# A change to a kernel

A Trainium2 kernel in Tile. Each change is traced through the code before it is run; then its result is given, and at the end why.

## The inputs

From the reference program:

~~~python
D_MODEL = 2048
BATCH = 1
SEQ = 256
DEPTH = 2
HEAD_DIM = 64
RWKV_HEADS = 16
NSA_HEADS = 16
D_RWKV = RWKV_HEADS * HEAD_DIM
D_NSA = NSA_HEADS * HEAD_DIM
D_MIX = D_RWKV + D_NSA
DECAY_LORA = 96
AAA_LORA = 96
MV_LORA = 64
GATE_LORA = 256
GN_EPS = 64e-5
NSA_KV_HEADS = 4
NSA_KV = NSA_KV_HEADS * HEAD_DIM
CMP_BLOCK = 32
CMP_STRIDE = 16
CMP_HIDDEN = 256
SEL_BLOCK = 64
N_SELECT = 8
WINDOW = 512
Q_BLOCK = 128
ROPE_THETA = 10000.0
NEG = -1e30
FORCE = 1e4
D_FF = 4 * D_MODEL
LN_EPS = 1e-5
DN_ALPHA = (2 * DEPTH) ** 0.25
DN_BETA = (8 * DEPTH) ** -0.25
RWKV_COLS = 3 * D_RWKV + DECAY_LORA + AAA_LORA + GATE_LORA
NSA_COLS = D_NSA + 6 * NSA_KV + 3 * NSA_HEADS
IN_COLS = RWKV_COLS + NSA_COLS
kernel_name = "hymba_rwkv7_nsa_deepnorm_adaln"
_drawn_inputs = setup_inputs
def setup_inputs(seed: int = 0) -> dict:
    key = jax.random.key(seed)
    keys = iter(jax.random.split(key, 40))
    nrm = lambda shape, s: jax.random.normal(next(keys), shape, jnp.float32) * s
    unif = lambda shape, lo, hi: jax.random.uniform(next(keys), shape, jnp.float32, lo, hi)
    L, D = DEPTH, D_MODEL
    return {
        "x": nrm((BATCH, SEQ, D), 1.0),
        "c": nrm((BATCH, D), 1.0),
        "w_ada": nrm((L, D, 6 * D), 0.2 * D ** -0.5),
        "b_ada": nrm((L, 6 * D), 0.02),
        "w_in": nrm((L, D, IN_COLS), D ** -0.5),
        "rwkv_mu": unif((L, RWKV_COLS), 0.0, 1.0),
        "rwkv_w0": unif((L, D_RWKV), -6.5, -1.5),
        "rwkv_w2": nrm((L, DECAY_LORA, D_RWKV), 0.5 * DECAY_LORA ** -0.5),
        "rwkv_a0": nrm((L, D_RWKV), 0.1),
        "rwkv_a2": nrm((L, AAA_LORA, D_RWKV), 0.5 * AAA_LORA ** -0.5),
        "rwkv_g2": nrm((L, GATE_LORA, D_RWKV), GATE_LORA ** -0.5),
        "rwkv_k_k": 0.85 + nrm((L, D_RWKV), 0.05),
        "rwkv_k_a": 1.0 + nrm((L, D_RWKV), 0.05),
        "rwkv_r_k": nrm((L, RWKV_HEADS, HEAD_DIM), 0.1),
        "rwkv_lnx_g": 1.0 + nrm((L, D_RWKV), 0.05),
        "rwkv_lnx_b": nrm((L, D_RWKV), 0.02),
        "rwkv_v0": nrm((L - 1, D_RWKV), 0.1),
        "rwkv_v1": nrm((L - 1, D_RWKV, MV_LORA), D_RWKV ** -0.5),
        "rwkv_v2": nrm((L - 1, MV_LORA, D_RWKV), 0.5 * MV_LORA ** -0.5),
        "nsa_cmp_pos": nrm((L, 2, CMP_BLOCK, HEAD_DIM), 0.1),
        "nsa_cmp_w1": nrm((L, 2, CMP_BLOCK * HEAD_DIM, CMP_HIDDEN), (CMP_BLOCK * HEAD_DIM) ** -0.5),
        "nsa_cmp_w2": nrm((L, 2, CMP_HIDDEN, HEAD_DIM), CMP_HIDDEN ** -0.5),
        "w_out": nrm((L, D_MIX, D), DN_BETA * D_MIX ** -0.5),
        "ln1_g": 1.0 + nrm((L, D), 0.05),
        "ln1_b": nrm((L, D), 0.02),
        "mlp_w1": nrm((L, D, D_FF), D ** -0.5),
        "mlp_w2": nrm((L, D_FF, D), DN_BETA * D_FF ** -0.5),
        "ln2_g": 1.0 + nrm((L, D), 0.05),
        "ln2_b": nrm((L, D), 0.02),
    }
def setup_inputs(seed=0):
    import zlib
    import numpy as np
    out = dict(_drawn_inputs(seed))
    spreads = {}
    factors = {'rwkv_w2': 8.0,
     'rwkv_a0': 6.341,
     'rwkv_k_k': 6.233,
     'rwkv_k_a': 5.112,
     'rwkv_lnx_g': 5.844,
     'rwkv_lnx_b': 8.0,
     'rwkv_v0': 8.0,
     'nsa_cmp_pos': 5.565}
    for name, (base, spread) in spreads.items():
        noise = np.random.default_rng([zlib.crc32(name.encode()), seed]).standard_normal(out[name].shape)
        drawn = base * np.exp(spread * noise) if base else spread * noise
        out[name] = __import__('jax').numpy.asarray(drawn.astype(out[name].dtype))
    for name, factor in factors.items():
        out[name] = (out[name] * factor).astype(out[name].dtype)
    return out
~~~

## The kernel

This version passes the check below. Parts that the changes do not touch are left out, as marked.

~~~python
import math
from contextlib import ExitStack
import numpy as np
import concourse.bacc as bacc
import concourse.bass as bass
import concourse.tile as tile
from concourse import mybir
from concourse.bass_utils import run_bass_kernel_spmd
FT = mybir.dt.float32
FR = mybir.dt.float32r
I32 = mybir.dt.int32
AF = mybir.ActivationFunctionType
OP = mybir.AluOpType
PSUM = bass.MemoryType.PSUM
D, T, NL, FF = 2048, 256, 2, 8192
ALPHA = float((2 * NL) ** 0.25)
LN_EPS, GN_EPS = 1e-5, 64e-5
NEG = -1e30
NC_CMP = 15
LAM = -0.5 * math.exp(-0.5)
PAIRS = [(4 * (2 * (j // 4)) + j % 4, 4 * (2 * (j // 4) + 1) + j % 4) for j in range(8)]
VOFF, _o = {}, 0
# ... lines 23 to 26 left out
NV = _o
# ... lines 28 to 33 left out
NCST = _o
def constants():
    f = np.float32
    c = np.zeros((128, NCST), f)
    def put(n, v):
        o, w = COFF[n]
        c[:, o:o + w] = v
# ... lines 41 to 46 left out
    rot = np.zeros((128, 128), f)
# ... lines 48 to 54 left out
    put("cos", np.tile(np.cos(ang).T, (4, 1)))
    put("sin", np.tile(np.sin(ang).T, (4, 1)))
# ... lines 57 to 65 left out
    hi = (p[:, None] // 64 == np.arange(2)[None]).astype(f)
# ... lines 67 to 70 left out
def lay_out(a):
# ... lines 72 to 81 left out
    RW, NB = 3520, 3520 + 1024
# ... lines 83 to 87 left out
    rk = lambda p: list(range(p * 128, p * 128 + 128)) + list(range(1024 + p * 128, 1024 + p * 128 + 128))
# ... lines 89 to 99 left out
    def normal(w):
        l, k, n = w.shape
        return w.reshape(l, k // 1024, 8, 128, n // 128, 128).transpose(0, 4, 1, 3, 2, 5).reshape(l, -1, 128, 1024)
    def kout(w, g):
        l, k, n = w.shape
        return w.reshape(l, k // (128 * g), g, 128, n).transpose(0, 1, 3, 2, 4).reshape(l, -1, 128, g * n)
    win = [kout(w[..., :1024], 1), np.concatenate([kout(w[:1, :, 1024:1536], 2), normal(w[1:, :, 1024:1536])], 0),
           normal(w[..., 1536:3584]), kout(w[..., 3584:4096], 2), normal(w[..., 4096:])]
# ... lines 108 to 114 left out
    out["w2"] = np.concatenate([normal(w[:, g * 2048:(g + 1) * 2048]) for g in range(4)], 1)
    ch = lambda v: v.reshape(NL, -1, 128).transpose(0, 2, 1)
    vec = np.zeros((NL, 128, NV), f)
    def put(n, v, l=slice(None)):
        o, wd = VOFF[n]
        vec[l, :, o:o + wd] = v
# ... lines 121 to 123 left out
    put("mu", ch(mu))
    for n, s in (("w0", "w0"), ("a0", "a0"), ("kk", "k_k"), ("ka", "k_a"), ("rk", "r_k"), ("lg", "lnx_g"), ("lb", "lnx_b")):
        put(n, ch(a["rwkv_" + s].reshape(NL, -1)))
    put("v0", a["rwkv_v0"].reshape(8, 128).T, 1)
# ... lines 128 to 133 left out
    out["g2"] = np.ascontiguousarray(a["rwkv_g2"].reshape(NL, 2, 128, 8, 128).transpose(0, 3, 2, 1, 4)).reshape(NL, 8, 128, 256)
    out["v1"] = np.ascontiguousarray(a["rwkv_v1"].reshape(8, 128, 64).transpose(1, 0, 2)).reshape(128, 512)
    out["v2"] = np.ascontiguousarray(a["rwkv_v2"].reshape(64, 1024))
    out["cw1"] = np.ascontiguousarray(a["nsa_cmp_w1"].reshape(NL, 2, 4, 4, 128, 256).transpose(0, 1, 2, 4, 3, 5)).reshape(NL, 2, 4, 128, 1024)
    out["cw2"] = np.ascontiguousarray(a["nsa_cmp_w2"].reshape(NL, 2, 2, 128, 64).transpose(0, 3, 1, 2, 4)).reshape(NL, 128, 256)
    pos = a["nsa_cmp_pos"].reshape(NL, 2, 16, 2, 64).transpose(0, 4, 1, 3, 2).reshape(NL, 64, 64)
    out["pos"] = np.concatenate([pos, pos], 1)
    return {k: np.ascontiguousarray(v, dtype=f) for k, v in out.items()}
def tile_trunk(tc, ap, outT, dbg=None):
    nc = tc.nc
    V, A, G, PE, SY = nc.vector, nc.scalar, nc.gpsimd, nc.tensor, nc.sync
    with ExitStack() as ctx:
        sb = ctx.enter_context(tc.tile_pool(name="sb", bufs=1))
        psp = ctx.enter_context(tc.tile_pool(name="psp", bufs=1, space=PSUM))
        drp = ctx.enter_context(tc.tile_pool(name="drp", bufs=1, space=bass.MemoryType.DRAM))
        BUFS = {"S": 56, "wf": 3, "wh": 2, "wl": 2, "UR": 8, "TM": 8, "BK": 8, "SV": 2, "QB": 2, "ZV": 2, "Us": 2, "rk": 4, "sh": 2,
                "loa": 2, "loc": 1, "sm": 2, "PT": 2, "tya": 6, "tyc": 6, "tyn": 8, "acc": 2, "mxa": 2, "mxc": 2, "mxn": 2}
        def st(tag, shape, dt=FT, name=None):
            if dbg is not None:
                dbg.setdefault("_sz", {})
                dbg["_sz"][tag] = max(dbg["_sz"].get(tag, 0), int(np.prod(shape[1:])) * 4 * BUFS.get(tag, 1))
            return sb.tile(shape, dt, name=name or tag, tag=tag, bufs=BUFS.get(tag, 1))
        def slab(dt=FT, name="slab"):
            return st("S", [128, T], dt, name)
        def mx(th, shape, name="mx"):
            return psp.tile(shape, FT, name=name, tag="mx" + th, bufs=2)
        def accb(shape, name="acc", tag="acc"):
            return psp.tile(shape, FT, name=name, tag=tag, bufs=2)
        def tiny(th, n, dt=FT):
            return st("ty" + th, [128, n], dt)
        cst = st("cst", [128, NCST])
        SY.dma_start(cst, ap["cst"])
        cs = lambda n: cst[:, COFF[n][0]:COFF[n][0] + COFF[n][1]]
        ident = cs("ident")
        Dt = st("Dt", [128, 32, 32])
        G.memset(Dt, 0.0)
        ax_d = drp.tile([128, 16, T], FT, name="ax_d")
        v_d = [drp.tile([128, 8, T], FT, name=f"v_d{l}") for l in range(NL)]
        def mm(o, l, r, start=True, stop=True):
            PE.matmul(o, l, r, start=start, stop=stop, skip_group_check=True)
        def dump(name, t):
            if dbg and name in dbg:
                SY.dma_start(dbg[name], t)
        def split(hi_src, lo_src=None):
            hi, lo = slab(FR, "hi"), slab(FR, "lo")
            A.copy(hi, hi_src)
            V.tensor_sub(lo, lo_src if lo_src is not None else hi_src, hi.bitcast(FT))
            return hi, lo
        def unit(src):
            wf = st("wf", [128, 1024])
            SY.dma_start(wf, src)
            wh, wl = st("wh", [128, 1024], FR), st("wl", [128, 1024], FR)
            with tc.high_priority(1000000):
                A.copy(wh, wf)
                V.tensor_sub(wl, wf, wh.bitcast(FT))
            return wh, wl
        def mm3(o, w, x, first, last):
            (wh, wl), (xh, xl) = w, x
            mm(o, wh, xh, first, False)
            mm(o, wl, xh, False, False)
            mm(o, wh, xl, False, last)
        def block(src, u0, xs, evict):
            acc = accb([128, T])
            for u in range(2):
                wh, wl = unit(src[u0 + u])
                for k in range(8):
                    s = slice(k * 128, k * 128 + 128)
                    mm3(acc, (wh[:, s], wl[:, s]), xs[u * 8 + k], u + k == 0, u * 8 + k == 15)
            with tc.high_priority(500000):
                evict(acc)
        def kouter(src, u0, xs, evict, wide=False):
            accs = [accb([128, 2, T], tag=t) for t in ("acc", "acc", "mxc", "mxc", "mxa", "mxa")[:6 if wide else 4]]
            for kt in range(16):
                if wide and kt % 2 == 0:
                    wide(kt // 2)
                wh, wl = unit(src[u0 + kt])
                for b in range(8):
                    s = slice(b * 128, b * 128 + 128)
                    mm3(accs[b // 2][:, b % 2], (wh[:, s], wl[:, s]), xs(kt), kt == 0 and b % 2 == 0, kt == 15)
                if wide and kt % 2 == 1:
                    wh, wl = unit(src[u0 + 16 + kt // 2])
                    for k in (kt - 1, kt):
                        for b in range(4):
                            s = slice(k % 2 * 512 + b * 128, k % 2 * 512 + b * 128 + 128)
                            mm3(accs[4 + b // 2][:, b % 2], (wh[:, s], wl[:, s]), xs(k), k == 0 and b % 2 == 0, k == 15)
            with tc.high_priority(500000):
                for b in range(12 if wide else 8):
                    evict(b, accs[b // 2][:, b % 2])
        def rsqrt(y, v, t):
            V.tensor_scalar(y.bitcast(I32), v.bitcast(I32), -0.5, 1597463007.0, op0=OP.mult, op1=OP.add)
            for _ in range(3):
                V.tensor_mul(t, y, y)
                V.scalar_tensor_tensor(t, t, -0.5, v, op0=OP.mult, op1=OP.mult)
                V.scalar_tensor_tensor(y, t, 1.5, y, op0=OP.add, op1=OP.mult)
        def head_rsqrt(th, sq, ind, floor, eps):
            rows = mx(th, [2, T], "rows")
            mm(rows, ind, sq)
            rs = st("ex" + th, [2, T], name="rows")
            A.copy(rs, rows)
            tp = mx(th, [128, 2, 2], "tp")
            for i in range(2):
                PE.transpose(tp[:, i], rs[:, i * 128:i * 128 + 128], ident[0:2, 0:2])
            v, y, t = tiny(th, 4), tiny(th, 4), tiny(th, 4)
            if floor is not None:
                V.tensor_scalar(v, tp.rearrange("p a b -> p (a b)"), floor, None, op0=OP.max)
            else:
                V.tensor_scalar(v, tp.rearrange("p a b -> p (a b)"), eps, None, op0=OP.add)
            rsqrt(y, v, t)
# ... lines 242 to 253 left out
        def vc(l, n, i=None, w=1):
            o, wd = VOFF[n]
            return vecs[l][:, o:o + wd] if i is None else vecs[l][:, o + i:o + i + w]
        def cond_half(h):
            cb, th = st("SV", [128, 1024], name="cond"), st("QB", [128, 1024], name="condt")
            src = ap["c"]
            SY.dma_start(cb, bass.AP(tensor=src.tensor, offset=src.offset + h * 1024, ap=[[0, 128], [1, 1024]]))
            A.activation(th, cb, AF.Tanh, scale=0.5)
            V.scalar_tensor_tensor(cb, th, 1.0, cb, op0=OP.add, op1=OP.mult)
            return cb
        def ada(l, b, h, cb):
            wa = st("QB", [128, 1024], name="wa")
            SY.dma_start(wa, ap["wada"][l, b, :, h * 1024:h * 1024 + 1024])
            mod, half = mods[l]
            init = vc(l, "bada", b) if h == 0 else half[:, b:b + 1]
            dst = (half if h == 0 else mod)[:, b:b + 1]
            V.tensor_tensor_reduce(wa, wa, cb, 0.5, init, OP.mult, OP.add, dst)
        MODG = {n: i * 16 for i, n in enumerate(("sh_m", "sc_m", "gt_m", "sh_f", "sc_f", "gt_f"))}
        def md(l, n, i=0, w=16):
            return mods[l][0][:, MODG[n] + i:MODG[n] + i + w]
        cT, cTt = st("cT", [128, 16]), tiny("n", 16)
        SY.dma_start(cT, ap["cT"])
        A.activation(cTt, cT, AF.Tanh, scale=0.5)
        V.scalar_tensor_tensor(cT, cTt, 1.0, cT, op0=OP.add, op1=OP.mult)
        V.tensor_scalar(cT, cT, 0.5, None, op0=OP.mult)
        one_sc = st("osc0", [128, 16])
        hs = []
        def ada_pe(src, u0, dst, tags):
            gv = psp.tile([128, 512], FT, name="gv", tag=tags[0], bufs=2)
            n = 1024 // tags[2]
            for u in range(8 * n):
                w = st(tags[1], [128, 2 // n, 512], name="wap")
                SY.dma_start(w, src[u0 + u // n].rearrange("p (a b) -> p a b", a=2)[:, u % n * (2 // n):(u % n + 1) * (2 // n)])
                for k in range(2 // n):
                    kt = u * 2 // n + k
                    r = slice(kt % 4 * 32, kt % 4 * 32 + 32)
                    mm(gv[r], cT[:, kt:kt + 1].to_broadcast([128, 32]), w[:, k], kt < 4, kt >= 12)
            gs = st("hsb", [128, 512], name="gs")
            A.copy(gs, gv)
            gt = mx("n", [128, 4, 128], "gt")
            for i in range(4):
                PE.transpose(gt[:, i], gs[:, i * 128:i * 128 + 128], ident)
            V.tensor_reduce(dst, gt[:, :, 0:128:32], axis=mybir.AxisListType.X, op=OP.add)
        def first(g):
            m4 = tiny("n", 4)
            ada_pe(ap["wad0"], 8 * g, m4, ("mxn", "UR", 512))
            ks = slice(2 * g, 2 * g + 2)
            V.tensor_add(md(0, "sh_m")[:, ks], m4[:, 0:2], vc(0, "bada", MODG["sh_m"] + 2 * g, 2))
            V.tensor_add(md(0, "sc_m")[:, ks], m4[:, 2:4], vc(0, "bada", MODG["sc_m"] + 2 * g, 2))
            V.tensor_scalar(one_sc[:, ks], md(0, "sc_m")[:, ks], 1.0, None, op0=OP.add)
            for kt in (2 * g, 2 * g + 1):
                x = st("BK", [128, T], name="xin")
                SY.dma_start(x, ap["xT"][:, kt])
                hi, lo, h = slab(FR, "hhi"), slab(FR, "hlo"), st("sh", [128, T + 1], name="h")
                A.activation(hi, x, AF.Identity, bias=md(0, "sh_m", kt, 1), scale=one_sc[:, kt:kt + 1])
                V.tensor_scalar(h[:, :T], x, one_sc[:, kt:kt + 1], md(0, "sh_m", kt, 1), op0=OP.mult, op1=OP.add)
                V.tensor_sub(lo, h[:, :T], hi.bitcast(FT))
                hs.append((hi, lo))
        for l in range(NL):
            dv = st(f"dv", [128, 28 + 8 * 5], name="dv")
            omu, hw0, ha0, hka, omka, hv0 = dv[:, 0:28], dv[:, 28:36], dv[:, 36:44], dv[:, 44:52], dv[:, 52:60], dv[:, 60:68]
            V.tensor_scalar(omu, vc(l, "mu"), -1.0, 1.0, op0=OP.mult, op1=OP.add)
            for dst, n in ((hw0, "w0"), (ha0, "a0"), (hka, "ka"), (hv0, "v0")):
                V.tensor_scalar(dst, vc(l, n), 0.5, None, op0=OP.mult)
            V.tensor_scalar(omka, vc(l, "ka"), -0.5, 1.0, op0=OP.mult, op1=OP.add)
            win = ap["win"][l]
            def shifted(acc, b, dst):
                t = st("sh", [128, T + 1], name="sht")
                G.memset(t[:, 0:1], 0.0)
                A.mul(t[:, 1:T + 1], acc, vc(l, "mu", b))
                V.scalar_tensor_tensor(dst, acc, omu[:, b:b + 1], t[:, 0:T], op0=OP.mult, op1=OP.add)
            lora, vT, rkt = {}, [None] * 8, {}
            def ev0(b, acc):
                t = st(f"lx{b}", [128, T]) if b < 4 else slab(name="vT") if b < 12 else st("rk", [128, T])
                shifted(acc, b, t)
                if b < 4:
                    lora[b] = t
                elif b < 12:
                    vT[b - 4] = t
                else:
                    rkt[b - 12] = t
# ... lines 335 to 409 left out
                V.scalar_tensor_tensor(sq, r, vc(l, "rk", pi), kp, op0=OP.mult, op1=OP.mult)
# ... lines 411 to 443 left out
            def rwkv_b(H):
# ... lines 445 to 455 left out
                yield
                O1 = st("QB", [128, 32, 32], name="O1")
                V.transpose(O1.rearrange("p u t -> p t u"), Tt)
                for h in range(2):
                    for q in range(2):
                        r0 = h * 64 + q * 32
                        for p in range(4):
                            (A.copy if q == 0 else V.tensor_copy)(H["TM"][p][h][r0:r0 + 32, :, q * 32:q * 32 + 32],
                                                                 O1[r0:r0 + 32, p * 4:p * 4 + 4])
                O2 = st("QB", [128, 32, 32], name="O2")
                V.transpose(O2.rearrange("p u c -> p c u"), Tt.rearrange("p i c -> p c i"))
                for h in range(2):
                    q0, q1 = h * 64, h * 64 + 32
                    hp = mx("c", [128, 4, 4, 32], "hp")
                    for p in range(4):
                        for c in range(4):
                            mm(hp[q1:q1 + 32, p, c], H["TM"][p][h][q0:q0 + 32, c, 32:64], O2[q0:q0 + 32, p * 4 + c])
                    hsb = st("hsb", [128, 4, 4, 32], name="hsb")
                    A.copy(hsb[q1:q1 + 32], hp[q1:q1 + 32])
                    xp = mx("c", [128, 4, 4, 32], "xp")
                    for p in range(4):
                        for c in range(4):
                            mm(xp[q0:q0 + 32, p, c], hsb[q1:q1 + 32, p, c], H["TM"][p][h][q1:q1 + 32, c, 32:64])
                    for p in range(4):
                        A.mul(H["TM"][p][h][q0:q0 + 32, :, 32:64], xp[q0:q0 + 32, p], -1.0)
            def rwkv_c(H):
                SV = H["SV"]
                og = H["og"] = [slab(name="og") for _ in range(4)]
                Sc = st("Sc", [128, 4, 64])
                G.memset(Sc, 0.0)
                for h in range(2):
                    G.memset(SV[h][h * 64:h * 64 + 64, :, 0], 0.0)
                for c in range(4):
                    up = mx("c", [128, 4, 64], "up")
                    for p in range(4):
                        for h in range(2):
                            mm(up[h * 64:h * 64 + 64, p], H["UR"][p][h][:, c, 0:64], SV[h][:, p, c])
                    us = st("Us", [128, 4, 64])
                    A.copy(us, up)
                    zp = mx("c", [128, 4, 64], "zp")
                    for p in range(4):
                        for h in range(2):
                            mm(zp[h * 64:h * 64 + 64, p], H["TM"][p][h][:, c, 0:64], us[:, p])
                    ZV = [st(f"ZV", [128, 4, 64]) for _ in range(2)]
                    for h in range(2):
                        me, ot = slice(h * 64, h * 64 + 64), slice(64 - h * 64, 128 - h * 64)
                        G.tensor_copy(ZV[h][ot], SV[h][ot, :, c])
                        if h == 0:
                            A.mul(ZV[h][me], zp[me], -1.0)
                        else:
                            V.tensor_scalar(ZV[h][me], zp[me], -1.0, None, op0=OP.mult)
                    if c < 3:
                        sp = mx("c", [128, 4, 64], "sp")
                        for p in range(4):
                            for h in range(2):
                                mm(sp[h * 64:h * 64 + 64, p], H["BK"][p][h][:, c], ZV[h][:, p])
                        t = st("Us", [128, 4, 64], name="snew")
                        V.tensor_add(t, sp, Sc)
                        pc = H["PC"][:, :, c:c + 1].to_broadcast([128, 4, 64])
                        for h in range(2):
                            me = slice(h * 64, h * 64 + 64)
                            V.tensor_mul(SV[h][me, :, c + 1], t[me], pc[me])
                        G.tensor_mul(Sc, t, pc)
                    op = mx("c", [128, 4, 64], "op")
                    for p in range(4):
                        for h in range(2):
                            o = op[h * 64:h * 64 + 64, p]
                            mm(o, SV[h][:, p, c], H["UR"][p][h][:, c, 64:128], True, False)
                            mm(o, ZV[h][:, p], H["TM"][p][h][:, c, 64:128], False, True)
                    for p in range(4):
                        A.copy(og[p][:, c * 64:c * 64 + 64], op[:, p])
                    yield
            def rwkv_out(H, p, pi):
# ... lines 529 to 539 left out
                gp = mx("c", [128, T], "gp2")
                mm(gp, g2[:, 0:128], lora[2], True, False)
                mm(gp, g2[:, 128:256], lora[3], False, True)
                mix[pi] = H["bv"][p]
                V.tensor_mul(mix[pi], cen, gp)
            def half_in(half):
                H = {"UR": [[None] * 2 for _ in range(4)], "TM": [[None] * 2 for _ in range(4)], "BK": [[None] * 2 for _ in range(4)],
                     "bv": [None] * 4, "SV": [st("SV", [128, 4, 4, 64], name="SV") for _ in range(2)],
                     "PC": st("PC", [128, 4, 4])}
                for p in range(4):
                    pi = half * 4 + p
                    for i in range(2):
                        b = 12 + 2 * pi + i
                        block(win, 2 * b if half == 0 else 2 * (b + 12), hs, lambda acc: ev0(b, acc))
                        side()
                    rwkv_a(pi, p, rkt.pop(2 * pi), rkt.pop(2 * pi + 1), H)
                return H
            def half_out(half, H):
                yield from rwkv_b(H)
                yield
                yield from rwkv_c(H)
                for p in range(4):
                    rwkv_out(H, p, half * 4 + p)
                    yield
            queue = []
            def side(n=1):
                for _ in range(n):
                    while queue:
                        try:
                            next(queue[0])
                            break
                        except StopIteration:
                            queue.pop(0)
            queue.append(half_out(0, half_in(0)))
            def rope(acc, dst):
                x = st("n1", [128, T], name="rx")
                A.copy(x, acc)
                rp = mx("n", [128, T], "rp")
                mm(rp, cs("rot"), x)
                V.tensor_mul(x, x, cs("cos"))
                s = st("n2", [128, T], name="rsn")
                V.tensor_mul(s, rp, cs("sin"))
                V.tensor_add(dst, x, s)
            def mid_ada(g):
                m4 = tiny("n", 4)
                ada_pe(ap["wad1"], 8 * g, m4, ("acc", "wf", 1024))
                o = 32 + 4 * g
                V.tensor_add(mods[0][0][:, o:o + 4], m4, vc(0, "bada", o, 4))
            u = 40
            cin = [[None] * 2 for _ in range(2)]
            for kv in range(2):
                for gp in range(2):
                    t = slab(name="cin")
                    cin[kv][gp] = t
                    block(win, u, hs, (lambda acc, t=t: rope(acc, t)) if kv == 0 else (lambda acc, t=t: A.copy(t, acc)))
                    u += 2
                    side()
            pos = st("pos", [128, 2, 2, 16])
            SY.dma_start(pos, ap["pos"][l].rearrange("p (a b c) -> p a b c", a=2, b=2))
            cw2 = st("cw2", [128, 2, 2, 64])
            SY.dma_start(cw2, ap["cw2"][l].rearrange("p (a b c) -> p a b c", a=2, b=2))
            kcd = st("kcd", [128, 2, 16])
            vcb = st("vcb", [64, 2, 128])
            G.memset(vcb, 0.0)
            def compress(kv):
                kcp = st("QN", [128, 16, 4, NC_CMP], name="kcp")
                for g in range(4):
                    rows = slice((g % 2) * 64, (g % 2) * 64 + 64)
                    for jj in range(2):
                        src = cin[kv][g // 2]
                        s = bass.AP(tensor=src.tensor, offset=src[rows, jj:jj + 1].offset, ap=[[src.ap[0][0], 64], [2, 16], [16, NC_CMP]])
                        V.tensor_add(kcp[jj * 64:jj * 64 + 64, :, g], s, pos[rows, kv, jj, :, None].to_broadcast([64, 16, NC_CMP]))
                hid = mx("n", [128, 2, 64], "hid")
                for q in range(4):
                    w = st("wf", [128, 4, 256], name="cw1")
                    SY.dma_start(w, ap["cw1"][l, kv, q].rearrange("p (a b) -> p a b", a=4))
                    for j in range(4):
                        for b in range(2):
                            mm(hid[:, b, 0:60], w[:, j, b * 128:b * 128 + 128], kcp[:, 4 * q + j].rearrange("p g c -> p (g c)"),
                               q + j + b == 0, q * 4 + j == 15)
                x, y = st("cg1", [128, 2, 60]), st("cg2", [128, 2, 60])
                A.copy(x, hid[:, :, 0:60])
                A.activation(y, x, AF.Square)
                V.tensor_scalar(y, y, 0.044715, 1.0, op0=OP.mult, op1=OP.add)
                V.tensor_mul(y, y, x)
                A.activation(y, y, AF.Tanh, scale=math.sqrt(2.0 / math.pi))
                V.scalar_tensor_tensor(x, y, 1.0, x, op0=OP.add, op1=OP.mult)
                if kv == 0:
                    kp = mx("n", [128, 2, 16], "kp")
                    for g in range(4):
                        o = kp[(g % 2) * 64:(g % 2) * 64 + 64, g // 2, 0:NC_CMP]
                        for b in range(2):
                            mm(o, cw2[:, 0, b], x[:, b, g * NC_CMP:(g + 1) * NC_CMP], b == 0, b == 1)
                    A.mul(kcd[:, :, 0:NC_CMP], kp[:, :, 0:NC_CMP], 0.5)
                else:
                    vp = mx("n", [64, 2, 64], "vp2")
                    for g in range(4):
                        o = vp[(g % 2) * 32:(g % 2) * 32 + NC_CMP, g // 2]
                        for b in range(2):
                            mm(o, x[:, b, g * NC_CMP:(g + 1) * NC_CMP], cw2[:, 1, b], b == 0, b == 1)
                    for h in range(2):
                        A.mul(vcb[h * 32:h * 32 + NC_CMP, :, h * 64:h * 64 + 64], vp[h * 32:h * 32 + NC_CMP], 0.5)
            Kd = [[None] * 2 for _ in range(2)]
            for br in range(2):
                for gp in range(2):
                    t = slab(name="Kd")
                    Kd[br][gp] = t
                    block(win, u, hs, lambda acc, t=t: rope(acc, t))
                    u += 2
                    side()
                compress(br)
            va = [accb([128, 512], "va") for _ in range(2)]
            for q in range(8):
                wh, wl = unit(win[u + q])
                for k in range(2):
                    xh, xl = hs[2 * q + k]
                    s = slice(k * 512, k * 512 + 512)
                    for i in range(2):
                        c = slice(i * 128, i * 128 + 128)
                        mm(va[i], xh[:, c], wh[:, s], q + k == 0, False)
                        mm(va[i], xl[:, c], wh[:, s], False, False)
                        mm(va[i], xh[:, c], wl[:, s], False, q + k == 8)
                if q % 2 == 1:
                    side()
            u += 8
            Vt = []
            for i in range(2):
                Vt.append([slab(name="Vt") for _ in range(2)])
                for a in range(2):
                    A.copy(Vt[i][a], va[i][:, a * T:a * T + T])
            def attend(j, q):
                gp = j // 4
                pc = st("pc", [128, 2, 2, 32])
                G.memset(pc, 0.0)
                for h in range(2):
                    rows = slice(h * 64, h * 64 + 64)
                    s = mx("n", [128, 2, 16], "cs")
                    for i in range(2):
                        mm(s[:, i, 0:NC_CMP], q[rows, i * 128:i * 128 + 128], kcd[rows, gp, 0:NC_CMP])
                    V.tensor_add(pc[:, :, h, 0:NC_CMP], s[:, :, 0:NC_CMP], cs("cadd").rearrange("p (a b) -> p a b", a=2)[:, :, 0:NC_CMP])
                pv = pc[:, :, :, 0:NC_CMP]
                m, sm = tiny("n", 4), tiny("n", 4)
                m4 = m.rearrange("p (a b) -> p a b", a=2)
                V.tensor_reduce(m4, pv, axis=mybir.AxisListType.X, op=OP.max)
                V.tensor_sub(pv, pv, m4[:, :, :, None].to_broadcast([128, 2, 2, NC_CMP]))
                A.activation(pv, pv, AF.Exp, scale=0.125)
                s4 = sm.rearrange("p (a b) -> p a b", a=2)
# ... lines 687 to 698 left out
                o = mx("a", [128, T], "ot")
                mm(o, vcb[:, gp], cts, True, False)
                for br in range(2):
                    for h in range(2):
                        rows = slice(h * 64, h * 64 + 64)
                        s = mx("n", [128, 384], "sc")
                        mm(s[:, 0:128], q[rows, 0:128], Kd[br][gp][rows, 0:128])
                        mm(s[:, 128:384], q[rows, 128:256], Kd[br][gp][rows])
                        P = st("sm", [128, 384], name="P")
                        m, z = tiny("n", 2), tiny("n", 2)
                        am = cs("amask")
                        V.tensor_tensor_reduce(P[:, 0:128], s[:, 0:128], am[:, 128:256], 1.0, -3e38, OP.add, OP.max, m[:, 0:1])
                        V.tensor_tensor_reduce(P[:, 128:384], s[:, 128:384], am, 1.0, -3e38, OP.add, OP.max, m[:, 1:2])
# ... lines 712 to 714 left out
                        V.reciprocal(z, z)
                        V.tensor_mul(z, z, gj[:, :, h, 1 + br])
                        V.tensor_scalar(P[:, 0:128], P[:, 0:128], z[:, 0:1], None, op0=OP.mult)
                        V.tensor_scalar(P[:, 128:384], P[:, 128:384], z[:, 1:2], None, op0=OP.mult)
                        pt = mx("n", [128, 384], "pt")
                        for i in range(3):
                            PE.transpose(pt[:, i * 128:i * 128 + 128], P[:, i * 128:i * 128 + 128], ident)
                        pts = st("PT", [128, 384], name="pts")
                        (A.copy if h == 0 else V.tensor_copy)(pts, pt)
                        g = gp * 2 + h
                        mm(o[rows, 0:T], Vt[0][br][:, g * 64:g * 64 + 64], pts[:, 0:256], False, False)
                        mm(o[rows, 128:T], Vt[1][br][:, g * 64:g * 64 + 64], pts[:, 256:384], False, True)
                mix[8 + j] = slab(name="mix")
                A.copy(mix[8 + j], o)
            assert u == 64
            H = half_in(1)
            side(20)
            queue.append(half_out(1, H))
            u = 80
            for j in range(8):
                q = st("q", [128, T])
                block(win, u, hs, lambda acc: rope(acc, q))
                u += 2
                if l == 0:
                    mid_ada(j)
                attend(j, q)
                side(2)
            side(20)
            if l == 0:
                for j in range(8, 12):
                    mid_ada(j)
            for j in range(16):
                mix[j] = split(mix[j])
            assert u == 96
            if dbg:
                for j in range(16):
                    if f"mixh{l}" in dbg:
                        SY.dma_start(dbg[f"mixh{l}"][:, j], mix[j][0].bitcast(FT))
                        SY.dma_start(dbg[f"mixl{l}"][:, j], mix[j][1].bitcast(FT))
            def norm_start():
                return {"t": [], "s0": None, "sd": None, "sq": None}
            def add_sq(N, d):
                x = st("a7", [128, T], name="d2")
                if N["sq"] is None:
                    N["sq"] = st("a3", [128, T], name="sq")
                    A.activation(N["sq"], d, AF.Square)
                else:
                    A.activation(x, d, AF.Square)
                    V.tensor_add(N["sq"], N["sq"], x)
# ... lines 764 to 787 left out
            def norm_end(N, emit):
# ... lines 789 to 804 left out
                AB = mx("n", [128, 2, 2, 128], "AB")
# ... lines 806 to 809 left out
                for m in range(16):
# ... lines 811 to 813 left out
                    emit(m, d)
            def affine(n, g, b, sc, sh):
                dvv = st("aff", [128, 4, 16], name=n)
                o = tiny("n", 16)
                V.tensor_scalar(o, sc, 1.0, None, op0=OP.add)
                V.tensor_mul(dvv[:, 0], g, o)
                V.tensor_mul(dvv[:, 1], b, o)
                V.tensor_add(dvv[:, 1], dvv[:, 1], sh)
                V.tensor_scalar(dvv[:, 2], g, ALPHA, None, op0=OP.mult)
                V.tensor_scalar(dvv[:, 3], b, ALPHA, None, op0=OP.mult)
                return dvv
            def modulated(m, xn, dv4, hs):
                hi, lo, h = slab(FR, "hhi"), slab(FR, "hlo"), st("sh", [128, T + 1], name="h")
                A.activation(hi, xn, AF.Identity, bias=dv4[:, 1, m:m + 1], scale=dv4[:, 0, m:m + 1])
                V.tensor_scalar(h[:, :T], xn, dv4[:, 0, m:m + 1], dv4[:, 1, m:m + 1], op0=OP.mult, op1=OP.add)
                V.tensor_sub(lo, h[:, :T], hi.bitcast(FT))
                hs.append((hi, lo))
            og1 = st("og1", [128, 16])
            V.tensor_scalar(og1, md(l, "gt_m"), 1.0, None, op0=OP.add)
            N = norm_start()
            res = [st("UR", [128, 2, T], name="res") for _ in range(8)]
            def ev_out(m, acc):
                x = st("BK", [128, T], name="axr")
                if l == 0:
                    SY.dma_start(x, ap["xT"][:, m])
                    A.mul(x, x, ALPHA)
                else:
                    SY.dma_start(x, ax_d[:, m])
                t = res[m // 2][:, m % 2]
                V.scalar_tensor_tensor(t, acc, og1[:, m:m + 1], x, op0=OP.mult, op1=OP.add)
                norm_add(N, t)
            wout = ap["wout"][l]
            kouter(wout, 0, lambda kt: mix[kt], ev_out)
            for m in range(8, 16):
                block(wout, 2 * m, mix, lambda acc: ev_out(m, acc))
            dv4 = affine("aff1", vc(l, "l1g"), vc(l, "l1b"), md(l, "sc_f"), md(l, "sh_f"))
            hs = []
            def emit1(m, xn):
                modulated(m, xn, dv4, hs)
                A.activation(xn, xn, AF.Identity, bias=dv4[:, 3, m:m + 1], scale=dv4[:, 2, m:m + 1])
            norm_end(N, emit1)
            if dbg and f"h{l}" in dbg:
                for m in range(16):
                    SY.dma_start(dbg[f"h{l}"][:, m], hs[m][0].bitcast(FT))
            ada_todo = []
            if l == 0:
                cc = [cond_half(0), cond_half(1)]
                ada_todo = [(0, b) for b in range(80, 96)] + [(1, b) for b in range(96)]
            def some_ada(n):
                for _ in range(n):
                    if ada_todo:
                        al, b = ada_todo.pop(0)
                        for h in range(2):
                            ada(al, b, h, cc[h])
            y = [st("TM", [128, 2, T], name="y") for _ in range(8)]
            og2 = st("og2", [128, 16])
            N = norm_start()
            w1, w2 = ap["w1"][l], ap["w2"][l]
            for g in range(4):
                hid = [None] * 16
                def ev_hid(b, acc):
                    t = st("sh", [128, T + 1], name="relu2")
                    A.activation(t[:, :T], acc, AF.Relu)
                    hi, lo = (st("S" if b >= 4 else "BK", [128, T], FR, n) for n in ("hi", "lo"))
                    A.activation(hi, t[:, :T], AF.Square)
                    V.tensor_mul(t[:, :T], t[:, :T], t[:, :T])
                    V.tensor_sub(lo, t[:, :T], hi.bitcast(FT))
                    hid[b] = (hi, lo)
                for b in range(16):
                    if g == 0 and b < 8:
                        if b == 0:
                            kouter(w1, 0, lambda kt: hs[kt], ev_hid)
                        continue
                    block(w1, 2 * (g * 16 + b), hs, lambda acc: ev_hid(b, acc))
                    some_ada(1)
                for m in range(16):
                    yt = y[m // 2][:, m % 2]
                    def ev_y(acc):
                        if g == 0:
                            A.copy(yt, acc)
                        elif g < 3:
                            V.tensor_add(yt, yt, acc)
                        else:
                            V.tensor_add(yt, yt, acc)
                            if m == 0:
                                V.tensor_scalar(og2, md(l, "gt_f"), 1.0, None, op0=OP.add)
                            t = res[m // 2][:, m % 2]
                            V.scalar_tensor_tensor(t, yt, og2[:, m:m + 1], t, op0=OP.mult, op1=OP.add)
                            norm_add(N, t)
                    block(w2, g * 32 + 2 * m, hid, ev_y)
                    some_ada(1)
            if l == 0:
                some_ada(200)
                del cc
                dv4 = affine("aff2", vc(l, "l2g"), vc(l, "l2b"), md(1, "sc_m"), md(1, "sh_m"))
                hs = []
                def emit2(m, xn):
                    modulated(m, xn, dv4, hs)
                    A.activation(xn, xn, AF.Identity, bias=dv4[:, 3, m:m + 1], scale=dv4[:, 2, m:m + 1])
                    SY.dma_start(ax_d[:, m], xn)
                norm_end(N, emit2)
            else:
                def emit3(m, xn):
                    V.tensor_scalar(xn, xn, vc(l, "l2g", m), vc(l, "l2b", m), op0=OP.mult, op1=OP.add)
                    SY.dma_start(outT[:, m], xn)
                norm_end(N, emit3)
def kernel(**inputs):
    arrays = lay_out(inputs)
    nc = bacc.Bacc("TRN2", target_bir_lowering=False, num_devices=1)
    aps = {n: nc.dram_tensor("in_" + n, a.shape, FT, kind="ExternalInput").ap() for n, a in arrays.items()}
    outT = nc.dram_tensor("outT", (128, 16, T), FT, kind="ExternalOutput").ap()
    with tile.TileContext(nc) as tc:
        tile_trunk(tc, aps, outT)
    r = run_bass_kernel_spmd(nc, [{"in_" + n: a for n, a in arrays.items()}], core_ids=[0])
    o = np.asarray(r.results[0]["outT"])
    return np.ascontiguousarray(o.transpose(1, 0, 2).reshape(D, T).T)[None]
~~~

## The check

Each version is built for the chip and then run in the instruction-level simulator with its race detector on. The run must end, and the outputs must be finite and agree with the reference within bounds. A version can fail by a data race, a semaphore race, a deadlock, NaN or inf, wrong values, a read of memory that it has not written, or a refusal by the build. The simulator fills memory that was never written with NaN and refuses most reads of bytes that still belong to an earlier tile. Tile gives a tile its slot at its first write; tiles of one tag take their slots in the order in which the code first writes them, while other ready work may be reordered; a deadlock over slots is found when the kernel is built.

## Change 1, to the kernel above

~~~diff
--- before.py
+++ after.py
@@ -146,7 +146,7 @@
         sb = ctx.enter_context(tc.tile_pool(name="sb", bufs=1))
         psp = ctx.enter_context(tc.tile_pool(name="psp", bufs=1, space=PSUM))
         drp = ctx.enter_context(tc.tile_pool(name="drp", bufs=1, space=bass.MemoryType.DRAM))
-        BUFS = {"S": 56, "wf": 3, "wh": 2, "wl": 2, "UR": 8, "TM": 8, "BK": 8, "SV": 2, "QB": 2, "ZV": 2, "Us": 2, "rk": 4, "sh": 2,
+        BUFS = {"S": 53, "OG": 4, "wf": 3, "wh": 2, "wl": 2, "UR": 8, "TM": 8, "BK": 8, "SV": 2, "QB": 2, "ZV": 2, "Us": 2, "rk": 4, "sh": 2,
                 "loa": 2, "loc": 1, "sm": 2, "PT": 2, "tya": 6, "tyc": 6, "tyn": 8, "acc": 2, "mxa": 2, "mxc": 2, "mxn": 2}
         def st(tag, shape, dt=FT, name=None):
             if dbg is not None:
@@ -192,15 +192,16 @@
             mm(o, wh, xh, first, False)
             mm(o, wl, xh, False, False)
             mm(o, wh, xl, False, last)
-        def block(src, u0, xs, evict):
-            acc = accb([128, T])
+        def block(src, u0, xs, evict, rot=False):
+            bank = accb([128, 2, T])
+            acc = bank[:, 0]
             for u in range(2):
                 wh, wl = unit(src[u0 + u])
                 for k in range(8):
                     s = slice(k * 128, k * 128 + 128)
                     mm3(acc, (wh[:, s], wl[:, s]), xs[u * 8 + k], u + k == 0, u * 8 + k == 15)
             with tc.high_priority(500000):
-                evict(acc)
+                evict(acc, bank[:, 1]) if rot else evict(acc)
         def kouter(src, u0, xs, evict, wide=False):
             accs = [accb([128, 2, T], tag=t) for t in ("acc", "acc", "mxc", "mxc", "mxa", "mxa")[:6 if wide else 4]]
             for kt in range(16):
@@ -288,9 +289,9 @@
                     kt = u * 2 // n + k
                     r = slice(kt % 4 * 32, kt % 4 * 32 + 32)
                     mm(gv[r], cT[:, kt:kt + 1].to_broadcast([128, 32]), w[:, k], kt < 4, kt >= 12)
-            gs = st("hsb", [128, 512], name="gs")
+            gs = st("QN", [128, 512], name="gs")
             A.copy(gs, gv)
-            gt = mx("n", [128, 4, 128], "gt")
+            gt = psp.tile([128, 4, 128], FT, name="gt", tag=tags[0], bufs=2)
             for i in range(4):
                 PE.transpose(gt[:, i], gs[:, i * 128:i * 128 + 128], ident)
             V.tensor_reduce(dst, gt[:, :, 0:128:32], axis=mybir.AxisListType.X, op=OP.add)
@@ -480,7 +481,7 @@
                         A.mul(H["TM"][p][h][q0:q0 + 32, :, 32:64], xp[q0:q0 + 32, p], -1.0)
             def rwkv_c(H):
                 SV = H["SV"]
-                og = H["og"] = [slab(name="og") for _ in range(4)]
+                og = H["og"] = [st("OG", [128, T], name="og") for _ in range(4)]
                 Sc = st("Sc", [128, 4, 64])
                 G.memset(Sc, 0.0)
                 for h in range(2):
@@ -571,17 +572,16 @@
                         except StopIteration:
                             queue.pop(0)
             queue.append(half_out(0, half_in(0)))
-            def rope(acc, dst):
+            def rope(acc, rp, dst):
                 x = st("n1", [128, T], name="rx")
                 A.copy(x, acc)
-                rp = mx("n", [128, T], "rp")
-                mm(rp, cs("rot"), x)
+                mm(rp, cs("rot"), x, False, True)
                 V.tensor_mul(x, x, cs("cos"))
                 s = st("n2", [128, T], name="rsn")
                 V.tensor_mul(s, rp, cs("sin"))
                 V.tensor_add(dst, x, s)
             def mid_ada(g):
-                m4 = tiny("n", 4)
+                m4 = st("m4", [128, 4])
                 ada_pe(ap["wad1"], 8 * g, m4, ("acc", "wf", 1024))
                 o = 32 + 4 * g
                 V.tensor_add(mods[0][0][:, o:o + 4], m4, vc(0, "bada", o, 4))
@@ -591,7 +591,7 @@
                 for gp in range(2):
                     t = slab(name="cin")
                     cin[kv][gp] = t
-                    block(win, u, hs, (lambda acc, t=t: rope(acc, t)) if kv == 0 else (lambda acc, t=t: A.copy(t, acc)))
+                    block(win, u, hs, lambda acc, rp, t=t: rope(acc, rp, t) if kv == 0 else A.copy(t, acc), True)
                     u += 2
                     side()
             pos = st("pos", [128, 2, 2, 16])
@@ -601,7 +601,7 @@
             kcd = st("kcd", [128, 2, 16])
             vcb = st("vcb", [64, 2, 128])
             G.memset(vcb, 0.0)
-            def compress(kv):
+            def compress_in(kv):
                 kcp = st("QN", [128, 16, 4, NC_CMP], name="kcp")
                 for g in range(4):
                     rows = slice((g % 2) * 64, (g % 2) * 64 + 64)
@@ -609,6 +609,8 @@
                         src = cin[kv][g // 2]
                         s = bass.AP(tensor=src.tensor, offset=src[rows, jj:jj + 1].offset, ap=[[src.ap[0][0], 64], [2, 16], [16, NC_CMP]])
                         V.tensor_add(kcp[jj * 64:jj * 64 + 64, :, g], s, pos[rows, kv, jj, :, None].to_broadcast([64, 16, NC_CMP]))
+                return kcp
+            def compress(kv, kcp):
                 hid = mx("n", [128, 2, 64], "hid")
                 for q in range(4):
                     w = st("wf", [128, 4, 256], name="cw1")
@@ -640,14 +642,17 @@
                     for h in range(2):
                         A.mul(vcb[h * 32:h * 32 + NC_CMP, :, h * 64:h * 64 + 64], vp[h * 32:h * 32 + NC_CMP], 0.5)
             Kd = [[None] * 2 for _ in range(2)]
+            kcp = compress_in(0)
             for br in range(2):
                 for gp in range(2):
                     t = slab(name="Kd")
                     Kd[br][gp] = t
-                    block(win, u, hs, lambda acc, t=t: rope(acc, t))
+                    block(win, u, hs, lambda acc, rp, t=t: rope(acc, rp, t), True)
                     u += 2
                     side()
-                compress(br)
+                compress(br, kcp)
+                if br == 0:
+                    kcp = compress_in(1)
             va = [accb([128, 512], "va") for _ in range(2)]
             for q in range(8):
                 wh, wl = unit(win[u + q])
@@ -732,8 +737,8 @@
             queue.append(half_out(1, H))
             u = 80
             for j in range(8):
-                q = st("q", [128, T])
-                block(win, u, hs, lambda acc: rope(acc, q))
+                q = st("rk", [128, T], name="q")
+                block(win, u, hs, lambda acc, rp: rope(acc, rp, q), True)
                 u += 2
                 if l == 0:
                     mid_ada(j)
~~~

### Trace

1. The diff, hunk by hunk.
 - `BUFS`: tag "S" goes from 56 to 53 slots of [128, 256] fp32, and a new tag "OG" gets 4 slots.
 - `block`: the accumulator becomes `bank = accb([128, 2, T])`, one 2 KiB bank. `acc` is its first half, and with `rot` the second half goes to `evict`.
 - `ada_pe`: `gs` moves from tag "hsb" to "QN", and `gt` moves from "mxn" to `tags[0]`.
 - `rwkv_c`: `og` moves from "S" to "OG".
 - `rope`: takes `rp` as an argument; its matmul becomes start=False, stop=True.
 - `mid_ada`: `m4` moves from "tyn" to a new tag "m4".
 - The `cin`, `Kd` and `q` blocks pass `True` and two-argument lambdas.
 - `compress` is split into `compress_in` (writes `kcp`, tag "QN") and `compress` (reads it).
 - `q` moves from tag "q" (1 slot) to "rk" (4 slots).

2. SBUF space. "S" loses 3 x 1024 bytes and "OG" adds 4 x 1024. Tag "q" (1024 bytes) disappears. "m4" adds 16 bytes before padding. "QN" is sized by `kcp`, 16*4*15*4 = 3840 bytes, so `gs` at 2048 bytes fits inside it. The net growth is essentially the small "m4" tile, so no space refusal follows from these lines.

3. PSUM shape. `[128, 2, T]` fp32 is 2*256*4 = 2048 bytes, exactly one bank. Tag "acc" already holds `kouter` tiles of that shape, so its slots do not grow. `gt` is [128, 4, 128] fp32 = 2048 bytes, also one bank, under "mxn" or "acc".

4. Does the rotation matmul with start=False add onto stale data in `bank[:, 1]`? The first `mm3` of the block issues `mm(o, wh, xh, first, False)` with first true at u = k = 0. The Trainium skill's PSUM page states that such a matmul clears the written-bits of the whole 2 KiB bank on the quadrants it writes, here all four. Later matmuls of the block set bits only on columns 0 to 255. The rotation matmul writes columns 256 to 511, finds their bits clear, and overwrites. It also depends on `x`, copied from the finished `acc`, so it comes after the whole group. This closes correctly.

5. Engine legality in `rope`. `V.tensor_mul(s, rp, cs("sin"))` has one PSUM input and one SBUF input, which VectorE allows. The rotation matmul writes PSUM from SBUF `x` and `cst`. For kv == 1 the lambda ignores `rp` and runs `A.copy(t, acc)`. `kv` is read while `block` runs, in the same trip, so its late binding is harmless.

6. `ada_pe` slots. In `first`, "mxn" has 2 slots: `gv` then `gt` for each g. `gt` depends on `gs`, which depends on `gv`, so two suffice. In `mid_ada`, "acc" hands out `gv`, `gt`, then the next block's bank; `gv` is released after `A.copy(gs, gv)` and `gt` after the reduce. `dst` is `m4`, written by the reduce before the add reads it.

7. `kcp` order. `compress_in(0)` comes after the four `cin` blocks and reads `cin[0]` and `pos`, which was loaded above. `compress_in(1)` comes after `compress(0, kcp)` in code, so the single "QN" slot is handed over after the last read of the first `kcp`. `mid_ada` takes "QN" only in the later q loop. Each `kcp` is written under that name before `hid` reads it.

8. "S" in the attention part. `hs` takes 32, `Kd` 4 and `Vt` 4. The allocation of `H["bv"]` is in the omitted part of `rwkv_a`. If its eight tiles are slabs, the base is 48, leaving 5 for `mix[8]` to `mix[12]` before the last q block releases `hs`. With `q` in four "rk" slots, blocks 6 and 7 need only attends 2 and 3 to have ended, and `rp` and `gt` no longer use "mxn". They can therefore run while `mix[13]` waits. No cycle appears here from the printed lines.

9. Does every other user of "S" fit in 53? `split` comes after the last use of `hs`: 32 new slabs, with at most 16 sources. `emit1` calls `modulated`, which writes `hi, lo = slab(FR, "hhi"), slab(FR, "hlo")` for 16 values of m: 32 slabs, after the `wout` blocks have read all of `mix`.

10. The MLP. `ev_hid` is unchanged and holds `hi, lo = (st("S" if b >= 4 else "BK", [128, T], FR, n) for n in ("hi", "lo"))`. The 16 trips split as follows: b = 0 to 3 take 8 "BK" slots, and b = 4 to 15 take 12 * 2 = 24 "S" slots. Together with `hs` this is 32 + 24 = 56, exactly the old count. The new count is 53.

11. The trips for g = 0 in layer 0:
 - after `hs`: 32 used;
 - b = 4: 34;
 - b = 7, the end of the `kouter` evictions: 40;
 - b = 13: 52;
 - b = 14: `hi` takes slot 53 and `lo` needs a 54th;
 - b = 15 would need the 55th and 56th.

12. Can anything release a slot before b = 14's `lo` is written?
 - The `hid` slabs are read by `block(w2, g * 32 + 2 * m, hid, ev_y)`. Its loop reads `xs[u * 8 + k]` for all 16 indices, so even m = 0 needs `hid[14]` and `hid[15]`. `hid[4]` is released only after m = 15's block, which has the same need.
 - The `hs` slabs are read by `block(w1, 2 * (g * 16 + b), hs, ...)` for every g up to 3. Their release needs the blocks of g = 3 to finish.
 - The g = 1 blocks follow the w2 blocks of g = 0 in tag "acc", whose tiles are first written in code order. They also need new "BK" slots for b = 0 to 3, still held by `hid[0]` to `hid[3]` of g = 0. They cannot run ahead to free `hs`.

13. Could moving `og` compensate? `og` is dead by the MLP: `rwkv_out` belongs to the attention part. The four "OG" slots carry another tag, and `ev_hid` asks for "S". The move lends the MLP nothing. The MLP needs 56 "S" slots whether or not `og` uses them.

14. So `lo` of b = 14 waits for a slot. The slot waits for either the w2 blocks, which wait for `hid[14]`, or the later w1 blocks, which wait for the w2 blocks. The cycle does not depend on scheduling order, and uses only printed lines. Tile assigns slots while scheduling, so the build finds it before the simulator can run.

15. Weighing. Steps 2 to 7 give no refusal and no wrong values. Step 8 leaves omitted lines, but none are needed for the verdict. Steps 10 to 14 give a certain shortage of three "S" slots in the MLP, a circular wait over slots. The forecast is a deadlock found while the kernel is built.

Verdict before the run: it deadlocks (chance of passing: 3 in 100).

### Result

The version deadlocked.

~~~text
DeadlockException: Deadlock detected!
Tile v2_19056 (needed by I-19058, InstDMACopy from kernel.py::363) is waiting for a slot of tag 'loa' of pool 'sb' (bufs=2); all of that tag's slots are held by v2_19032, v2_19044.
Tile Sc_23086 (needed by I-23087, InstMemset from kernel.py::486) is waiting for a slot of tag 'Sc' (without tag= or offset=, a tile's tag is its name) of pool 'sb' (bufs=1); all of that tag's slots are held by Sc_20504.
Tile g2_21202 (needed by I-21203, InstDMACopy from kernel.py::531) is waiting for a slot of tag 'loc' of pool 'sb' (bufs=1); all of that tag's slots are held by g2_21092.
Tile pc_22961 (needed by I-22962, InstMemset from kernel.py::678) is waiting for a slot of tag 'pc' (without tag= or offset=, a tile's tag is its name) of pool 'sb' (bufs=1); all of that tag's slots are held by pc_22603.
Tile lo_9967 (needed by I-9970, InstTensorTensor from kernel.py::885) is waiting for a slot of tag 'S' of pool 'sb' (bufs=53); all of that tag's slots are held by hhi_8758, hhi_8767, hhi_8776, hhi_8785, hhi_8794, hhi_8803, hhi_8812, hhi_8821, hhi_8830, hhi_8839, hhi_8848, hhi_8857, hhi_8866, hhi_8875, hhi_8884, hhi_8893, hi_9433, hi_9440, hi_9447, hi_9454, hi_9522, hi_9596, hi_9670, hi_9744, hi_9818, hi_9892, hi_9966, hlo_8759, hlo_8768, hlo_8777, hlo_8786, hlo_8795, hlo_8804, hlo_8813, hlo_8822, hlo_8831, hlo_8840, hlo_8849, hlo_8858, hlo_8867, hlo_8876, hlo_8885, hlo_8894, lo_9434, lo_9441,  [cut]
Tile wh_10190 (needed by I-10192, InstTensorCopy from kernel.py::187) is waiting for a slot of tag 'wh' (without tag= or offset=, a tile's tag is its name) of pool 'sb' (bufs=2); all of that tag's slots are held by wh_10084, wh_10152.
Tile wf_10286 (needed by I-10287, InstDMACopy from kernel.py::184) is waiting for a slot of tag 'wf' (without tag= or offset=, a tile's tag is its name) of pool 'sb' (bufs=3); all of that tag's slots are held by wf_10188, wf_10218, wf_10256.
[cut]
~~~

## Trying a fix

Steps 10 to 14 found this fault. The message's `lo_9967` at line 885 is the `lo` of b = 14: tag 'S' has bufs=53, held by 16 `hhi`, 16 `hlo`, 11 `hi` up to `hi_9966` and, since the list is cut, by count 10 `lo`. A repair must house three more tiles, and "OG" is idle there.

~~~diff
--- before.py
+++ after.py
@@ -880,5 +880,5 @@
                     t = st("sh", [128, T + 1], name="relu2")
                     A.activation(t[:, :T], acc, AF.Relu)
-                    hi, lo = (st("S" if b >= 4 else "BK", [128, T], FR, n) for n in ("hi", "lo"))
+                    hi, lo = (st("BK" if b < 4 else "OG" if b < 6 else "S", [128, T], FR, n) for n in ("hi", "lo"))
                     A.activation(hi, t[:, :T], AF.Square)
                     V.tensor_mul(t[:, :T], t[:, :T], t[:, :T])
~~~

Trips 4 and 5 fill the four "OG" slots, so the MLP asks "S" for 32 + 20 = 52 of 53. Each later g gets "OG" back after the w2 blocks, as it does "BK". SBUF space stays equal. The `og` tiles should be dead by then, though part of `rwkv_out` is left out. The remaining risk is layer 1 or the attention part with 53 slabs, where left-out allocations count; a pass is likely. Chance of passing: 86 in 100.

The patched version passed the check.

The pass bears out that the MLP now fits: 32 + 20 = 52 "S" slabs and four tiles in "OG". The patch cures the fault for the check, though the patched version was not run on a chip. It keeps every line of the change and gives up only that "OG" served `og` alone: trips 4 and 5 now share its slots in turn with `og`. The forecast guessed at left-out lines of `rwkv_out`; the pass found no deadlock there.

## Why change 1 failed

A tile takes its slot at its first write, and keeps it until its last access is done. The tiles of a tag that must be live together therefore have to fit its `bufs` in each phase; a tile that can wait for a release does not count. Before the change, 56 slots covered the MLP's need exactly, with none to spare; `og` left "S" in another phase and so lowered nothing here. The other waits in the message are likely backlog behind this one.

On a chip. The build stops while the instructions are being ordered, so no program exists and nothing reaches a chip.

The trace in hindsight. Step 11 decided it, naming the very tile that found no slot, and steps 12 and 14 close the cycle as the code shows. Step 8 rested on the left-out part of `rwkv_a` for where `H["bv"]` lives and reached only a conditional count; step 13's remark that `og` is dead by the MLP leans on `rwkv_out`, partly left out. The patched version keeps 53 "S" slots, `q` in "rk" and the rotation in the second half of the bank, so the pass agrees with step 4 and settles the open point of step 8 for this check. Step 7 is inexact where it says that `mid_ada` takes "QN" only in the q loop: in layer 0 four more calls follow that loop, and `first` takes "QN" through `ada_pe` as well. Neither changes the verdict. No second fault showed.

To carry over. When a tag's `bufs` is cut, for instance because one user moved to another tag, recount the tiles of that tag that must be live together in every phase of the kernel, since the phase that sets the peak may not contain the moved user.
